# When a product group prefetches the raw weight blocks of the next group

A Trainium2 kernel in Tile, reviewed for correctness before it was run.

## The reference

~~~python
import math
import jax, jax.numpy as jnp
from jax import lax
import numpy as np
D_MODEL = 2048
BATCH = 1
SEQ = 1024
DEPTH = 1
PLE_DIM = 256
ATTN_WIDTH = D_MODEL // 2
POOL_WIDTH = D_MODEL - ATTN_WIDTH
HEAD_DIM = 64
N_HEADS = ATTN_WIDTH // HEAD_DIM
N_KV_HEADS = max(1, N_HEADS // 8)
KV_GROUP = N_HEADS // N_KV_HEADS
WINDOW = 128
BLOCK = WINDOW
POOL_WINDOWS = (2, 4, 8, 16)
N_POOL_GROUPS = len(POOL_WINDOWS)
POOL_GROUP_DIM = POOL_WIDTH // N_POOL_GROUPS
REL_BUCKETS = 32
REL_MAX_DIST = 128
LN_EPS = 1e-5
DEEPNORM_ALPHA = (2.0 * DEPTH) ** 0.25
DEEPNORM_BETA = (8.0 * DEPTH) ** -0.25
Q_COLS = N_HEADS * HEAD_DIM
KV_COLS = N_KV_HEADS * HEAD_DIM
SPLIT_SIZES = (Q_COLS, KV_COLS, KV_COLS, ATTN_WIDTH, POOL_WIDTH, POOL_WIDTH)
SPLIT_POINTS = tuple(int(c) for c in np.cumsum(SPLIT_SIZES)[:-1])
IN_COLS = int(sum(SPLIT_SIZES))
kernel_name = "hymba_swa_sink_pool_deepnorm"
def t5_causal_bucket(dist):
    max_exact = REL_BUCKETS // 2
    d = jnp.maximum(dist, 0)
    d_f = jnp.maximum(d, 1).astype(jnp.float32)
    large = max_exact + (jnp.log(d_f / max_exact) / math.log(REL_MAX_DIST / max_exact)
                         * (REL_BUCKETS - max_exact)).astype(jnp.int32)
    large = jnp.minimum(large, REL_BUCKETS - 1)
    return jnp.where(d < max_exact, d, large)
def band_geometry():
    qq = jnp.arange(BLOCK)[:, None]
    kk = jnp.arange(2 * BLOCK)[None, :]
    dist = qq + BLOCK - kk
    in_window = (dist >= 0) & (dist < WINDOW)
    return dist, in_window
def layer_norm(x, gain, bias):
    xf = x.astype(jnp.float32)
    mu = jnp.mean(xf, axis=-1, keepdims=True)
    var = jnp.mean(jnp.square(xf - mu), axis=-1, keepdims=True)
    y = (xf - mu) * lax.rsqrt(var + LN_EPS)
    return (y * gain.astype(jnp.float32) + bias.astype(jnp.float32)).astype(x.dtype)
def banded_sink_attention(q, k, v, sinks, bias_hqk, valid):
    B, S, _ = q.shape
    nblk = S // BLOCK
    qb = q.reshape(B, nblk, BLOCK, N_KV_HEADS, KV_GROUP, HEAD_DIM)
    pad = ((0, 0), (BLOCK, 0), (0, 0))
    kp = jnp.pad(k, pad).reshape(B, nblk + 1, BLOCK, N_KV_HEADS, HEAD_DIM)
    vp = jnp.pad(v, pad).reshape(B, nblk + 1, BLOCK, N_KV_HEADS, HEAD_DIM)
    kb = jnp.concatenate([kp[:, :-1], kp[:, 1:]], axis=2)
    vb = jnp.concatenate([vp[:, :-1], vp[:, 1:]], axis=2)
    scale = 1.0 / math.sqrt(HEAD_DIM)
    scores = jnp.einsum('bnqhgd,bnkhd->bnhgqk', qb, kb).astype(jnp.float32) * scale
    scores = scores + bias_hqk[None, None]
    scores = jnp.where(valid[None, :, None, None], scores, -1e30)
    s_sink = sinks.astype(jnp.float32).reshape(N_KV_HEADS, KV_GROUP)[None, None, :, :, None, None]
    m = jnp.maximum(jnp.max(scores, axis=-1, keepdims=True), s_sink)
    e = jnp.exp(scores - m)
    denom = jnp.sum(e, axis=-1, keepdims=True) + jnp.exp(s_sink - m)
    probs = (e / denom).astype(v.dtype)
    out = jnp.einsum('bnhgqk,bnkhd->bnqhgd', probs, vb)
    return out.reshape(B, S, N_HEADS * HEAD_DIM)
def multiscale_pool(u, w_pool, pool_scale):
    B, S, _ = u.shape
    ug = u.reshape(B, S, N_POOL_GROUPS, POOL_GROUP_DIM).astype(jnp.float32)
    cs = jnp.cumsum(ug, axis=1)
    t = jnp.arange(S)
    means = []
    for g, w in enumerate(POOL_WINDOWS):
        c = cs[:, :, g]
        lagged = jnp.pad(c[:, :S - w], ((0, 0), (w, 0), (0, 0)))
        count = jnp.minimum(t + 1, w).astype(jnp.float32)[None, :, None]
        means.append((c - lagged) / count)
    pooled = jnp.stack(means, axis=2)
    diff = (pooled - ug).astype(u.dtype)
    mixed = jnp.einsum('bsgc,gcd->bsgd', diff, w_pool)
    return mixed.reshape(B, S, POOL_WIDTH) * pool_scale
def hybrid_layer(x, p_i, w_in, b_in, w_out, sinks, w_pool, pool_scale, w_ple, w_gate_ple,
                 ln_gain, ln_bias, bias_hqk, valid):
    h = jnp.einsum('bsd,dc->bsc', x, w_in) + b_in
    q, k, v, g_attn, u_pool, g_pool = jnp.split(h, SPLIT_POINTS, axis=-1)
    a = banded_sink_attention(q, k, v, sinks, bias_hqk, valid) * jax.nn.silu(g_attn)
    b = multiscale_pool(u_pool, w_pool, pool_scale) * jax.nn.silu(g_pool)
    mix = jnp.einsum('bsc,cd->bsd', jnp.concatenate([a, b], axis=-1), w_out)
    ple = jax.nn.sigmoid(jnp.einsum('bsd,de->bse', x, w_gate_ple)) * jnp.einsum('bsp,pd->bsd', p_i, w_ple)
    return layer_norm(DEEPNORM_ALPHA * x + mix + ple, ln_gain, ln_bias)
def setup_inputs(seed: int = 0) -> dict:
    key = jax.random.key(seed)
    ks = jax.random.split(key, 14)
    f32 = jnp.float32
    x = jax.random.normal(ks[0], (BATCH, SEQ, D_MODEL), f32)
    p = jax.random.normal(ks[1], (DEPTH, BATCH, SEQ, PLE_DIM), f32)
    w_in = jax.random.normal(ks[2], (DEPTH, D_MODEL, IN_COLS), f32) * D_MODEL ** -0.5
    b_in = jax.random.normal(ks[3], (DEPTH, IN_COLS), f32) * 0.02
    w_out = jax.random.normal(ks[4], (DEPTH, D_MODEL, D_MODEL), f32) * (D_MODEL ** -0.5 * DEEPNORM_BETA)
    attn_sinks = jax.random.normal(ks[5], (DEPTH, N_HEADS), f32) * 0.5
    rel_bias = jax.random.normal(ks[6], (REL_BUCKETS, N_HEADS), f32) * 0.1
    w_pool = jax.random.normal(ks[7], (DEPTH, N_POOL_GROUPS, POOL_GROUP_DIM, POOL_GROUP_DIM), f32) * POOL_GROUP_DIM ** -0.5
    pool_scale = 1.0 + 0.1 * jax.random.normal(ks[8], (DEPTH, POOL_WIDTH), f32)
    w_ple = jax.random.normal(ks[9], (DEPTH, PLE_DIM, D_MODEL), f32) * PLE_DIM ** -0.5
    w_gate_ple = jax.random.normal(ks[10], (DEPTH, D_MODEL, D_MODEL), f32) * D_MODEL ** -0.5
    ln_gain = 1.0 + 0.02 * jax.random.normal(ks[11], (DEPTH, D_MODEL), f32)
    ln_bias = 0.02 * jax.random.normal(ks[12], (DEPTH, D_MODEL), f32)
    return {"x": x, "p": p, "w_in": w_in, "b_in": b_in, "w_out": w_out,
            "attn_sinks": attn_sinks, "rel_bias": rel_bias, "w_pool": w_pool,
            "pool_scale": pool_scale, "w_ple": w_ple, "w_gate_ple": w_gate_ple,
            "ln_gain": ln_gain, "ln_bias": ln_bias}
def reference(x, p, w_in, b_in, w_out, attn_sinks, rel_bias, w_pool, pool_scale, w_ple,
              w_gate_ple, ln_gain, ln_bias):
    S = x.shape[1]
    nblk = S // BLOCK
    dist, in_window = band_geometry()
    bias_hqk = jnp.transpose(rel_bias[t5_causal_bucket(dist)], (2, 0, 1)).astype(jnp.float32)
    bias_hqk = bias_hqk.reshape(N_KV_HEADS, KV_GROUP, BLOCK, 2 * BLOCK)
    k_pos = (jnp.arange(nblk) * BLOCK - BLOCK)[:, None, None] + jnp.arange(2 * BLOCK)[None, None, :]
    valid = in_window[None] & (k_pos >= 0)
    for i in range(DEPTH):
        x = hybrid_layer(x, p[i], w_in[i], b_in[i], w_out[i], attn_sinks[i], w_pool[i],
                         pool_scale[i], w_ple[i], w_gate_ple[i], ln_gain[i], ln_bias[i],
                         bias_hqk, valid)
    return x
_drawn_inputs = setup_inputs
def setup_inputs(seed=0):
    import zlib
    import numpy as np
    out = dict(_drawn_inputs(seed))
    spreads = {}
    factors = {'b_in': 8.0,
     'attn_sinks': 61.315,
     'rel_bias': 26.333,
     'pool_scale': 3.58,
     'ln_gain': 8.44,
     'ln_bias': 8.442}
    for name, (base, spread) in spreads.items():
        noise = np.random.default_rng([zlib.crc32(name.encode()), seed]).standard_normal(out[name].shape)
        drawn = base * np.exp(spread * noise) if base else spread * noise
        out[name] = __import__('jax').numpy.asarray(drawn.astype(out[name].dtype))
    for name, factor in factors.items():
        out[name] = (out[name] * factor).astype(out[name].dtype)
    return out
~~~

## The kernel before

This version deadlocked:

~~~text
DeadlockException: Deadlock detected!
Tile raw_130_249 (needed by I-275, InstDMACopy from kernel.py::80) is waiting for a slot of tag 'raw' of pool 'r' (bufs=6); all of that tag's slots are held by raw_126_245, raw_128_247, raw_138_257, raw_139_258, raw_140_261, raw_141_262.
Tile b11h_294_1125 (needed by I-1127, InstTensorCopy from kernel.py::147) is waiting for a slot of tag 'b11h' of pool 'x' (bufs=1); all of that tag's slots are held by b11h_166_323.
Tile b21h_300_1143 (needed by I-1145, InstTensorCopy from kernel.py::147) is waiting for a slot of tag 'b21h' of pool 'x' (bufs=1); all of that tag's slots are held by b21h_168_333.
Tile b22h_338_1363 (needed by I-1365, InstTensorCopy from kernel.py::147) is waiting for a slot of tag 'b22h' of pool 'x' (bufs=1); all of that tag's slots are held by b22h_216_635.
If the tiles on a line above must be live at the same time, raise bufs= for their tag or give some of them another tag.
  line 811, in kernel: with tile.TileContext(nc) as tc:
~~~

~~~python
from contextlib import ExitStack
import numpy as np
import concourse.bass as bass
import concourse.tile as tile
from concourse import mybir
from concourse.masks import make_identity
F32 = mybir.dt.float32
F32R = mybir.dt.float32r
AF = mybir.ActivationFunctionType
ALU = mybir.AluOpType
PSUM = bass.MemoryType.PSUM
DRAM = bass.MemoryType.DRAM
P = 128
T = 512
H = 4 * P
D = 2048
NB = 16
ALPHA = 2.0 ** 0.25
EPS = 1e-5
NEG = -1e30
Q0, KB, VB, GA0, U0, GP0 = 0, 8, 9, 10, 18, 26
C_BIN, C_PS, C_G, C_B, C_SINK, C_HEAD, C_N = 0, 34, 42, 58, 74, 138, 202
UNITS = {"p1": "b11", "p2": "b21", "p6": "t2", "p5": "t1", "p7": "t3", "p3": "b22", "p4": "t4"}
ALONE = ("p1", "p2", "p6", "p5", "p7", "p3", "p4")
BESIDE = ("p1", "p2", "p5", "p6", "p7", "p3", "p4")
PLAIN = ("a11", "a12", "a21", "a22")
BANKS = ("qa", "qb"), ("qa", "qb"), ("sc", "sc")
F1, F2 = 768, 256
class Job:
    def __init__(self, w, b0, b1, half, first, done, tokens=2 * T, plain=False):
        self.w, self.b, self.half, self.first, self.done = w, (b0, b1), half, first, done
        self.tokens, self.plain = tokens, plain
class Layer:
    def __init__(self, ctx, tc, x, p, win, wgate, wout, wple, wpool, cst, rel, out):
        self.tc, self.nc = tc, tc.nc
        self.x, self.p, self.wple, self.wpool, self.rel, self.out = x, p, wple, wpool, rel, out
        self.win, self.wgate, self.wout = win, wgate, wout
        self.ctx = ctx
        self.dram = self.pool("dram", 1, space=DRAM)
        self.ps = self.pool("ps", 1, space=PSUM)
        self.fix = self.pool("fix", 1)
        self.sm = self.pool("sm", 3)
        self.wp = self.pool("w", 4)
        self.rp = self.pool("r", 6)
        self.sp = self.pool("s1", 2)
        self.clock = 0
        self.slot_n = T + 16
        self.todo = {}
        self.n = 0
        self.cst = self.fix.tile([P, C_N], F32, name="cst")
        self.cst_src = cst
        self.groups, self.seq = [], []
        self.raw, self.unit, self.part, self.s1 = {}, {}, {}, {}
        self.n_raw = self.n_split = self.n_used = 0
    def pool(self, n, b, ctx=None, **k):
        return (ctx or self.ctx).enter_context(self.tc.tile_pool(name=n, bufs=b, **k))
    def name(self, s):
        self.n += 1
        return f"{s}_{self.n}"
    def tile(self, pool, shape, tag, dt=F32, **k):
        return pool.tile(list(shape), dt, name=self.name(tag), tag=tag, **k)
    def slot(self, dt=F32):
        return self.tile(self.slots, [P, self.slot_n], "s", dt)
    def extra(self, dt=F32):
        return self.tile(self.extras, [P, T], "e", dt)
    def bank(self, tag, bufs, shape=(P, T)):
        return self.tile(self.ps, shape, tag, bufs=bufs)
    def scratch(self, s):
        n = self.name(s)
        return self.dram.tile([P, 2 * T], F32, name=n, tag=n)
    def c(self, i, n=1):
        return self.cst[:, i : i + n]
    def tt(self, out, a, b, op, eng=None):
        return (eng or self.nc.vector).tensor_tensor(out=out, in0=a, in1=b, op=op)
    def ident_act(self, out, a, bias=0.0, scale=1.0):
        self.nc.scalar.activation(out, a, AF.Identity, bias=bias, scale=scale)
    def lo(self, out, a, hi):
        self.tt(out, a, hi.bitcast(F32), ALU.subtract)
    def load(self, out, src):
        self.nc.sync.dma_start(out=out, in_=src)
        return out
    def fetch(self, src, extra=False):
        s = self.extra() if extra and self.extras else self.slot()
        return self.load(s[:, : src.shape[-1]], src)
    def split(self, src):
        n = src.shape[-1]
        hi, lo = self.slot(F32R)[:, :n], self.slot(F32R)[:, :n]
        self.nc.scalar.copy(out=hi, in_=src)
        self.lo(lo, src, hi)
        return hi, lo
    def after(self, n, fn):
        self.todo.setdefault(self.clock + n, []).append(fn)
    def tick(self):
        self.clock += 1
        for fn in self.todo.pop(self.clock, []):
            fn()
    def drain(self):
        while self.todo:
            self.tick()
    def mm3(self, ps, w, x, start, stop):
        (wh, wl), (xh, xl) = w, x
        mm = self.nc.tensor.matmul
        mm(ps, wh, xh, start=start, stop=False, skip_group_check=True)
        mm(ps, wh, xl, start=False, stop=False, skip_group_check=True)
        mm(ps, wl, xh, start=False, stop=stop, skip_group_check=True)
    def add(self, *jobs):
        order = PLAIN if jobs[0].plain else ALONE if len(jobs) == 1 else BESIDE
        self.groups.append((jobs, order))
        self.seq += [(j, o) for o in order for j in jobs]
    def load_raw(self, job):
        if id(job) not in self.raw:
            self.raw[id(job)] = [self.tile(self.rp, [P, 2 * H], "raw") for _ in range(2)]
            for i in range(2):
                self.load(self.raw[id(job)][i], job.w[job.b[i], job.half])
    def make_unit(self, i):
        job, o = self.seq[i]
        L, nc = self, self.nc
        self.load_raw(job)
        r0, r1 = self.raw[id(job)]
        a11, a12, a21, a22 = r0[:, :H], r0[:, H:], r1[:, :H], r1[:, H:]
        if o in ("p5", "p6") and id(job) not in self.s1:
            s1 = self.s1[id(job)] = self.tile(self.sp, [P, H], "s1")
            L.tt(s1, a21, a22, ALU.add, nc.gpsimd)
            L.tt(a21, a11, a21, ALU.subtract, nc.gpsimd)
            L.tt(a11, s1, a11, ALU.subtract, nc.gpsimd)
            L.tt(a12, a12, a11, ALU.subtract, nc.gpsimd)
        src = {"p1": a11, "p2": a12, "p5": self.s1.get(id(job)), "p6": a11, "p7": a21, "p3": a12, "p4": a22,
               "a11": a11, "a12": a12, "a21": a21, "a22": a22}[o]
        hi, lo = self.tile(self.wp, [P, H], "wh", F32R), self.tile(self.wp, [P, H], "wl", F32R)
        nc.scalar.copy(out=hi, in_=src)
        L.lo(lo, src, hi)
        self.unit[i] = (hi, lo)
        if o in ("p4", "a22"):
            self.raw[id(job)] = None
    def units_to(self, n):
        while self.n_split < min(n, len(self.seq)):
            self.make_unit(self.n_split)
            self.n_split += 1
    def take(self):
        i = self.n_used
        self.n_used += 1
        self.units_to(i + 4)
        return self.unit.pop(i)
    def split_unit(self, u, src):
        hi, lo = (self.tile(self.xp, [P, 4, self.F], f"{u}{s}", F32R) for s in "hl")
        for k in range(4):
            self.nc.scalar.copy(out=hi[:, k], in_=src[k])
            self.lo(lo[:, k], src[k], hi[:, k])
        self.x_set[u] = (hi, lo)
    def set_from(self, get, F, keep=None, first=None):
        r = {}
        def fetch(u, extra=0):
            h, k0 = int(u[2]) - 1, 4 * (int(u[1]) - 1)
            r[u] = [self.fetch(get(h, k0 + k), k < extra) for k in range(4)]
        def split(u):
            self.F = F
            self.split_unit(u, r[u])
        def s0():
            split("b11")
            if not first:
                fetch("b12", 4)
        def s1():
            split("b21")
            self.sub(r, "t1", "b12", "b11", "b11", keep)
            if not first:
                fetch("b22", 2)
        def s2():
            split("t1")
            self.sub(r, "t2", "b22", "t1", None if keep else "t1", keep)
        def s3():
            split("t2")
            self.sub(r, "t3", "b22", "b12", "b12", keep)
        def s4():
            split("t3")
            self.sub(r, "t4", "b21", "t2", "b21", keep)
        def begin():
            if first:
                first(fetch)
                return
            fetch("b11")
            fetch("b21")
        return [begin, s0, s1, s2, s3, s4, lambda: split("b22"), lambda: split("t4")]
    def sub(self, r, u, a, b, place, keep):
        out = []
        for k in range(4):
            x, y = r[a][k], r[b][k]
            o = r[place][k] if place else self.slot()[:, : x.shape[-1]]
            self.tt(o, x, y, ALU.subtract, self.nc.gpsimd)
            if keep:
                self.load(keep[u][k], o)
            out.append(o)
        r[u] = out
    def set_kept(self, get, keep):
        r = {}
        def fetch(i):
            if i < 7:
                u = UNITS[BESIDE[i]]
                h, k0 = int(u[2:] or 1) - 1, 4 * (int(u[1]) - 1)
                r[u] = [self.fetch(keep[u][k] if u in keep else get(h, k0 + k)) for k in range(4)]
        def step(i):
            self.F = T
            u = UNITS[BESIDE[i]]
            self.split_unit(u, r.pop(u))
            fetch(i + 1)
        return [lambda: fetch(0)] + [lambda i=i: step(i) for i in range(7)]
    def load_part(self, job):
        if id(job) in self.part:
            return
        self.part[id(job)] = tiles = []
        for b in job.b:
            t = self.new_part(b)
            if job.first is not None:
                self.load(t, job.first(b))
                self.on_part(b, t)
            tiles.append(t)
    def gather(self, dst, ps, first):
        if first:
            self.nc.scalar.copy(out=dst, in_=ps)
        else:
            self.tt(dst, dst, ps, ALU.add)
    def run_group(self, g, steps=()):
        jobs, order = self.groups[g]
        ahead = [j for js, _ in self.groups[g + 1 : g + 2] for j in js]
        st = {}
        for i, job in enumerate(jobs):
            self.load_raw(job)
            self.load_part(job)
            st[job] = dict(tags=BANKS[i], out=self.part.pop(id(job)))
        for j in ahead:
            self.load_raw(j)
        for step in steps[:2]:
            step()
        for i, o in enumerate(order):
            for step in steps[i + 2 : i + 3]:
                step()
            for job in jobs:
                self.product(job, o, st[job])
                if i == 3 and job is jobs[-1]:
                    for j in ahead[:1]:
                        if j.plain == job.plain and j.tokens == job.tokens:
                            self.load_part(j)
                self.tick()
    def product(self, job, o, s):
        first = job.first is None
        c11, c12, c21, c22 = (t[:, h] for t in s["out"] for h in range(2))
        ta, tb = s["tags"]
        wh, wl = self.take()
        xh, xl = self.x_set[UNITS[o]]
        n = xh.shape[-1]
        if o in ("p1", "p2", "p5"):
            s[o] = self.bank(ta if o == "p1" else tb, 2)[:, :n]
        ps = s["p5" if o == "p3" else o if o in s else "p1"]
        for k in range(4):
            f = slice(k * P, (k + 1) * P)
            self.mm3(ps, (wh[:, f], wl[:, f]), (xh[:, k], xl[:, k]), k == 0 and o in s, k == 3)
        if o in ("p1", "p2"):
            self.gather(c11, ps, first and o == "p1")
        elif o == "p5":
            self.gather(c22, ps, first)
        elif o == "p6":
            self.gather(c12, ps, first)
        elif o == "p7":
            self.gather(c22, ps, False)
        elif o == "p3":
            self.gather(c12, ps, False)
        else:
            self.gather(c21, ps, first)
            for b, t in zip(job.b, s["out"]):
                job.done(b, t)
    def run_plain(self, g):
        (job,), order = self.groups[g]
        self.load_raw(job)
        self.load_part(job)
        for js, _ in self.groups[g + 1 : g + 2]:
            self.load_raw(js[0])
        tiles = self.part.pop(id(job))
        for i in range(2):
            ps = self.bank(BANKS[0][i], 2)[:, :F2]
            for u in range(2):
                wh, wl = self.take()
                for k in range(4):
                    f = slice(k * P, (k + 1) * P)
                    self.mm3(ps, (wh[:, f], wl[:, f]), self.x_plain(4 * u + k), u + k == 0, u + k == 4)
                if u:
                    self.tt(tiles[i], tiles[i], ps, ALU.add)
                    job.done(job.b[i], tiles[i])
                self.tick()
    def k_build(self, g, src):
        nc = self.nc
        s, o = slice(64 * g, 64 * g + 64), slice(64 - 64 * g, 128 - 64 * g)
        for h in range(2):
            kf = src[h]
            self.ident_act(kf[s], kf[s], self.c(C_BIN + KB)[s])
            kh, kl = self.kk[h] = tuple(self.tile(self.kv, [P, T], f"k{i}{h}", F32R) for i in "hl")
            for d in (s, o):
                nc.scalar.copy(out=kh[d], in_=kf[s])
            for d in (s, o):
                self.lo(kl[d], kf[s], kh[s])
    def v_build(self, g, src):
        nc = self.nc
        def build(h):
            vf = src[h]
            ps = self.bank("tr", 1, (P, 4, 2, 64))
            for i in range(4):
                nc.tensor.transpose(ps[:, i].rearrange("p g d -> p (g d)"), vf[:, i * P : (i + 1) * P], self.ident)
            v = self.vv[h] = self.tile(self.kv, [P, 4, P], f"v{h}", F32R)
            nc.scalar.copy(out=v[:, :, 0:64], in_=ps[:, :, g])
            self.lo(v[:, :, 64:128], ps[:, :, g], v[:, :, 0:64])
        for h in range(2):
            self.ident_act(src[h], src[h], self.c(C_BIN + VB))
            self.after(2 + h, lambda h=h: build(h))
    def queries(self, j, c):
        self.ident_act(c, c, self.b8[:, j : j + 1], 0.125)
        self.load(self.qd[j], c.rearrange("p h t -> p (h t)"))
    def heads(self, h, j):
        nc, g = self.nc, j // 4
        st = self.tile(self.sm, [P, 64], "st")
        mx, neg, sk, den, rec = (st[:, 8 * i : 8 * i + 8] for i in range(5))
        qs, sc, pt, pv, pre, bias = [], {}, {}, {}, [], []
        def begin():
            rq = self.fetch(self.qd[j][:, h * T : h * T + T])
            bias.append(self.slot()[:, :T].rearrange("p (e k) -> p e k", e=2))
            self.load(bias[0], self.rel[j])
            qs.extend([self.slot(F32R), self.slot(F32R)])
            a, b = slice(0, 64), slice(64, 128)
            nc.scalar.copy(out=qs[0][a, :T], in_=rq[a, :T])
            self.lo(qs[0][b, :T], rq[a, :T], qs[0][a, :T])
            nc.scalar.copy(out=qs[1][b, :T], in_=rq[b, :T])
            self.lo(qs[1][a, :T], rq[b, :T], qs[1][b, :T])
        def k0(bq):
            return P if h == 0 and bq == 0 else 0
        def score(bq):
            sc[bq] = self.slot()[:, :T].rearrange("p (e k) -> p e k", e=2)
            ps = self.bank("sc", 2, (P, 2, 256))
            z = k0(bq)
            if bq:
                win = [(h, (bq - 1) * P, 0, 2 * P)]
            else:
                win = ([(0, 3 * P, 0, P)] if h else []) + [(h, 0, P, P)]
            for e in range(2):
                q = qs[e][:, bq * P : (bq + 1) * P]
                for hh, o, at, n in win:
                    for i, kk in enumerate(self.kk[hh]):
                        nc.tensor.matmul(ps[:, e, at : at + n], q, kk[:, o : o + n], start=i == 0, stop=i == 1)
            for e in range(2):
                nc.vector.tensor_tensor_reduce(
                    out=sc[bq][:, e, z:], in0=ps[:, e, z:], in1=bias[0][:, e, z:], op0=ALU.add, op1=ALU.max, scale=1.0,
                    scalar=self.c(C_SINK + 8 * j + 2 * bq + e), accum_out=mx[:, 2 * bq + e : 2 * bq + e + 1])
        def shift():
            nc.vector.tensor_scalar(out=neg, in0=mx, scalar1=-1.0, scalar2=None, op0=ALU.mult)
            self.tt(sk, self.c(C_SINK + 8 * j, 8), neg, ALU.add)
            nc.scalar.activation(sk, sk, AF.Exp)
        def softmax(bq):
            z, h2 = k0(bq), slice(2 * bq, 2 * bq + 2)
            for e in range(2):
                i = 2 * bq + e
                nc.scalar.activation(sc[bq][:, e, z:], sc[bq][:, e, z:], AF.Exp, bias=neg[:, i : i + 1],
                                     accum_out=den[:, i : i + 1])
            self.tt(den[:, h2], den[:, h2], sk[:, h2], ALU.add)
            nc.vector.reciprocal(out=rec[:, h2], in_=den[:, h2])
            old, cur = sc[bq][:, :, 0:P], sc[bq][:, :, P:]
            if z == 0:
                self.tt(cur, old, cur, ALU.add, nc.gpsimd)
            for e in range(2):
                i = 2 * bq + e
                nc.gpsimd.tensor_scalar(out=cur[:, e], in0=cur[:, e], scalar1=rec[:, i : i + 1],
                                        scalar2=1.0, op0=ALU.mult, op1=ALU.mult)
        def trans(bq):
            ps = self.bank("tr", 1)
            for i in range(2):
                for e in range(2):
                    o = (2 * i + e) * P
                    nc.tensor.transpose(ps[:, o : o + P], sc[bq + i][:, e, P:], self.ident)
            hi, lo = self.slot(), self.slot()
            nc.scalar.copy(out=hi.bitcast(F32R)[:, :T], in_=ps)
            self.tt(lo[:, :T], ps, hi[:, :T], ALU.subtract)
            for i, a in enumerate((hi, lo)):
                for side in range(2):
                    o = self.slot(F32R)
                    a4, o4 = (t[:, :T].rearrange("p (c q) -> p c q", c=4) for t in (a, o))
                    sign = 1 if side else -1
                    nc.gpsimd.affine_select(out=o4, in_=a4, pattern=[[0, 4], [sign, P]], compare_op=ALU.is_ge, fill=0.0,
                                            base=0 if side else -1, channel_multiplier=-sign)
                    pt[bq // 2, side, i] = o
        def value(bq):
            if bq % 2 == 0:
                pv[0] = self.bank("pv", 1, (P, 2, 2, P))
            ps = pv[0]
            z = k0(bq) // P
            o = 256 * (bq % 2)
            ms = [(s, i) for s in range(z, 2) for i in range(2)]
            for s, i in ms:
                b = 4 * h + bq - 1 + s
                nc.tensor.matmul(ps[:, bq % 2], self.vv[b // 4][:, b % 4], pt[bq // 2, s, i][:, o : o + 256],
                                 start=(s, i) == ms[0], stop=(s, i) == ms[-1])
            if bq % 2 == 1:
                if not pre:
                    pre.append(self.slot())
                low = self.slot()
                low = low[0:64, :T].rearrange("p (b e q) -> p b e q", b=2, e=2)
                nc.scalar.copy(out=low, in_=ps[64:128])
                f = slice((bq - 1) * P, (bq + 1) * P)
                for e in range(2):
                    o = pre[0][64 * e : 64 * e + 64, f].rearrange("p (b q) -> p b q", b=2)
                    self.tt(o, ps[0:64, :, e], low[:, :, e], ALU.add)
            if bq == 3:
                self.load(self.pre[j][:, h * T : h * T + T], pre[0][:, :T])
        begin()
        for bq in range(4):
            self.after(3 + bq, lambda bq=bq: score(bq))
        self.after(8, shift)
        for bq in range(4):
            self.after(9 + bq // 2, lambda bq=bq: softmax(bq))
            self.after(20 + 4 * (bq // 2) + bq % 2, lambda bq=bq: value(bq))
        for bq in (0, 2):
            self.after(14 + 2 * bq, lambda bq=bq: trans(bq))
    def gate_attn(self, j, c):
        nc = self.nc
        nc.scalar.activation(c, c, AF.Silu, bias=self.c(C_BIN + GA0 + j))
        for h in range(2):
            f = slice(h * T, h * T + T)
            pre = self.fetch(self.pre[j][:, f])
            self.tt(pre, pre, c[:, h], ALU.mult, nc.gpsimd)
            self.load(self.cc[j][:, f], pre)
    def gate_pool(self, j, c):
        nc = self.nc
        nc.scalar.activation(c, c, AF.Silu, bias=self.c(C_BIN + GP0 + j))
        self.load(self.sgp[j], c.rearrange("p h t -> p (h t)"))
    def pool_u(self, j, c):
        nc, g = self.nc, j // 2
        w = 2 << g
        out = []
        for h in range(2):
            u = self.slot()
            if h == 0:
                nc.gpsimd.memset(u[:, 0:16], 0.0)
            else:
                self.ident_act(u[:, 0:16], c[:, 0, T - 16 :], self.c(C_BIN + U0 + j))
            self.ident_act(u[:, 16:], c[:, h], self.c(C_BIN + U0 + j))
            cur, d, first = u, 1, 1
            while d < w:
                nxt = self.slot()
                end = 2 * d == w
                f = 16 if end else first
                self.tt(nxt[:, f:], cur[:, f:], cur[:, f - d : T + 16 - d], ALU.add, nc.gpsimd)
                cur, d = nxt, 2 * d
                first = first + d
            if h == 0:
                self.tt(cur[:, 16 : 16 + 16], cur[:, 16 : 16 + 16], self.c(C_HEAD + 16 * g, 16), ALU.mult, nc.gpsimd)
            nc.vector.scalar_tensor_tensor(out=cur[:, 16:], in0=cur[:, 16:], scalar=1.0 / w, in1=u[:, 16:],
                                           op0=ALU.mult, op1=ALU.subtract)
            out.append(self.split(cur[:, 16:]))
        self.diff[j] = out
        if j % 2:
            self.after(4, lambda: self.mix(g))
    def mix(self, g):
        nc = self.nc
        f = slice((g % 2) * T, (g % 2) * T + T)
        wh, wl = (t.rearrange("p (k d) -> p k d", k=2) for t in self.split(self.fetch(self.wpool[g // 2][:, f])))
        for h in range(2):
            for e in range(2):
                ps = self.bank("sc", 2)
                for k in range(2):
                    s = slice(e * P, (e + 1) * P)
                    self.mm3(ps, (wh[:, k, s], wl[:, k, s]), self.diff[2 * g + k][h], k == 0, k == 1)
                j = 2 * g + e
                sg = self.fetch(self.sgp[j][:, h * T : h * T + T])
                nc.vector.scalar_tensor_tensor(out=sg, in0=ps, scalar=self.c(C_PS + j), in1=sg, op0=ALU.mult, op1=ALU.mult)
                self.load(self.cc[8 + j][:, h * T : h * T + T], sg)
    def embed_in(self):
        self.pp = {}
        for h in range(2):
            for k in range(2):
                r = self.fetch(self.p[h][:, k])
                hi, lo = ((self.extra if 4 * h + 2 * k + i < 6 else self.slot)(F32R)[:, :T] for i in range(2))
                self.nc.scalar.copy(out=hi, in_=r)
                self.lo(lo, r, hi)
                self.pp[h, k] = (hi, lo)
    def embed_w(self, i):
        if i < 8:
            f = slice((i % 2) * T, (i % 2) * T + T)
            self.we[i] = [t.rearrange("p (b k m) -> p b k m", b=2, k=2) for t in self.split(self.fetch(self.wple[i // 2][:, f]))]
    def embed(self, j, c):
        nc = self.nc
        nc.scalar.activation(c, c, AF.Sigmoid)
        def rest(h):
            ps = self.bank("sc", 2)
            for k in range(2):
                self.mm3(ps, tuple(t[:, j % 2, k] for t in self.we[j // 2]), self.pp[h, k], k == 0, k == 1)
            xx = self.fetch(self.xb(h, j))
            self.tt(c[:, h], c[:, h], ps, ALU.mult)
            nc.vector.scalar_tensor_tensor(out=c[:, h], in0=xx, scalar=ALPHA, in1=c[:, h], op0=ALU.mult, op1=ALU.add)
            if h:
                self.load(self.r[j], c.rearrange("p h t -> p (h t)"))
        for h in range(2):
            self.after(1 + 2 * (j % 2) + h, lambda h=h: rest(h))
        if j % 2:
            self.after(1, lambda: self.embed_w(j // 2 + 1))
    def xb(self, h, k):
        return self.x[h, k // 2][:, k % 2]
    def norm_begin(self, n, at, new):
        return dict(n=n, at=at, new=new, d={}, first=[], s=None, low=set(),
                    cut=[(i, min(i + T, n)) for i in range(0, n, T)])
    def norm_add(self, L, j, d):
        L["d"][j] = d
        if j in L["low"]:
            self.tt(L["sum"], L["sum"], d, ALU.add)
            self.norm_square(L, d)
            return
        L["first"].append(d)
        k = len(L["first"])
        if k == 2:
            L["sum"] = L["new"]("sum")
            self.tt(L["sum"], L["first"][0], d, ALU.add)
        elif 2 < k <= 4:
            self.tt(L["sum"], L["sum"], d, ALU.add)
        if L["s"] is not None:
            self.tt(d, d, L["s"], ALU.subtract)
            self.tt(L["sum"], L["sum"], d, ALU.add)
            self.norm_square(L, d)
    def norm_lower(self, L, j, d):
        if L["s"] is not None:
            self.tt(d, d, L["s"], ALU.subtract)
            L["low"].add(j)
    def norm_square(self, L, d):
        if "sq" not in L:
            L["sq"] = L["new"]("sq")
            self.nc.scalar.activation(L["sq"], d, AF.Square)
            return
        q = L["new"]("q")
        self.nc.scalar.activation(q, d, AF.Square)
        self.tt(L["sq"], L["sq"], q, ALU.add, self.nc.gpsimd)
    def norm_spread(self, L, out, w, src):
        for i, e in L["cut"]:
            ps = self.bank("sc", 2)[:, : e - i]
            self.nc.tensor.matmul(ps, w, src[:, i:e], start=True, stop=True)
            self.nc.scalar.copy(out=out[:, i:e], in_=ps)
    def norm_shift(self, L):
        nc = self.nc
        m4 = L["new"]("q").bitcast(F32R)
        nc.scalar.copy(out=m4, in_=L["sum"])
        sh = L["new"]("sh")
        self.norm_spread(L, sh, self.ones4, m4)
        L["s"] = sh
        nc.vector.scalar_tensor_tensor(out=L["sum"], in0=sh, scalar=-4.0, in1=L["sum"], op0=ALU.mult, op1=ALU.add)
        for i, d in enumerate(L["first"]):
            self.tt(d, d, sh, ALU.subtract)
            if i >= 4:
                self.tt(L["sum"], L["sum"], d, ALU.add)
            self.norm_square(L, d)
    def norm_mean(self, L):
        nc, n = self.nc, L["n"] // P
        ps = self.bank("pv", 1, (P, 16))
        for i, a in enumerate((L["sum"], L["sq"])):
            for b in range(n):
                nc.tensor.matmul(ps[:, n * i + b : n * i + b + 1], a[:, b * P : (b + 1) * P], self.mean[:, 0:1],
                                 start=True, stop=True)
        L["m"] = L["new"]("sh")
        self.norm_spread(L, L["m"], self.mean, L["sum"])
        st = self.tile(self.sm, [P, 64], "st")
        mom, msq, var, L["rstd"] = st[:, : 2 * n], st[:, 16 : 16 + n], st[:, 24 : 24 + n], st[:, 32 : 32 + n]
        nc.vector.tensor_copy(out=mom, in_=ps[:, : 2 * n])
        self.tt(msq, mom[:, :n], mom[:, :n], ALU.mult)
        nc.vector.scalar_tensor_tensor(out=var, in0=mom[:, n:], scalar=EPS, in1=msq, op0=ALU.add, op1=ALU.subtract)
        self.tt(L["rstd"], var, self.mhalf[:, :n], ALU.pow, nc.gpsimd)
    def norm_scale(self, L):
        nc, n = self.nc, L["n"] // P
        dg = L["new"]("q")
        for b in range(n):
            f = slice(b * P, b * P + P)
            nc.scalar.activation(dg[:, f], self.ident, AF.Copy, scale=L["rstd"][:, b : b + 1])
        L["a"] = L["new"]("sum")
        self.norm_spread(L, L["a"], self.ones, dg)
    def norm_out(self, L, j, e1=None, e2=None):
        d = L["d"].pop(j)
        self.tt(d, d, L["m"], ALU.subtract, e1)
        self.tt(d, d, L["a"], ALU.mult, e2)
        self.ident_act(d, d, self.c(C_B + j), self.c(C_G + j))
        for i, e in L["cut"]:
            h, f = divmod(L["at"] + i, T)
            self.load(self.out[h, j][:, f : f + e - i], d[:, i:e])
    def run(self):
        nc, tc, fix = self.nc, self.tc, self.fix
        warm = fix.tile([P, 256], F32R, name="warm")
        nc.vector.memset(warm.bitcast(F32), 0.0)
        wps = self.bank("tr", 1)[:, :256]
        for i in range(14):
            nc.tensor.matmul(wps, warm[:, :P], warm, start=True, stop=True)
        hid = [self.scratch("h") for _ in range(34)]
        gat = [self.scratch("g") for _ in range(NB)]
        self.qd = [self.scratch("q") for _ in range(8)]
        self.pre = [self.scratch("pre") for _ in range(8)]
        self.sgp = [self.scratch("sgp") for _ in range(8)]
        self.r = [self.scratch("r") for _ in range(NB)]
        kvd = {b: self.scratch("kv") for b in (KB, VB)}
        co = [self.scratch("co") for _ in range(NB)]
        self.cc = [self.scratch("cc") for _ in range(NB)]
        kept = {u: [self.dram.tile([P, T], F32, name=f"{u}{k}", tag=f"{u}{k}") for k in range(4)] for u in ("t1", "t2", "t3", "t4")}
        self.diff, self.we, self.kk, self.vv, self.x_set = {}, {}, {}, {}, {}
        win, wgate, wout = self.win, self.wgate, self.wout
        pairs = lambda b, n: [(b + 2 * i, b + 2 * i + 1) for i in range(n)]
        flat = lambda c: c.rearrange("p h t -> p (h t)")
        halves = lambda t: t.rearrange("p (h t) -> p h t", h=2)
        store = lambda w: hid if w is win else gat
        qkv = [(win, *p) for p in [(KB, VB)] + pairs(Q0, 4)]
        ga, gp, u = ([(win, *p) for p in pairs(b, 4)] for b in (GA0, GP0, U0))
        rest = gp + u + ga[:1] + [(wgate, *p) for p in pairs(0, 8)] + ga[1:]
        def keep(where):
            return lambda b, c: self.load(where[b], flat(c))
        def kept_part(where):
            return lambda b: halves(where[b])
        def finish(b, c):
            if b in (KB, VB):
                self.load(kvd[b], flat(c))
            else:
                self.queries(b - Q0, c)
        def consume(w):
            def done(b, c):
                if w is wgate:
                    self.embed(b, c)
                elif b >= GP0:
                    self.gate_pool(b - GP0, c)
                elif b >= U0:
                    self.pool_u(b - U0, c)
                else:
                    self.gate_attn(b - GA0, c)
            return done
        def jobs(todo, half, first, done, tokens=2 * T):
            return [Job(w, b0, b1, half, first(w), done(w), tokens) for w, b0, b1 in todo]
        s1 = jobs(qkv, 0, lambda w: None, lambda w: keep(hid))
        s2 = jobs(qkv, 1, lambda w: kept_part(hid), lambda w: finish)
        s2 += jobs(rest, 1, lambda w: None, lambda w: keep(store(w)))
        s3 = jobs(rest, 0, lambda w: kept_part(store(w)), consume)
        mixed = [(wout, *p) for p in pairs(0, 8)]
        s4 = jobs(mixed, 1, lambda w: kept_part(self.r), lambda w: keep(co))
        s5 = jobs(mixed, 0, lambda w: lambda b: co[b][:, :F1].rearrange("p (h t) -> p h t", h=2), lambda w: lambda b, c: self.norm_first(b, c), F1)
        s6 = [Job(w, b0, b1, 0, lambda b: co[b][:, F1:], lambda b, c: self.norm_second(b, c), F2, plain=True) for w, b0, b1 in mixed]
        self.add(*s1[:3])
        self.add(*s1[3:])
        for s in (s2, s3, s4, s5):
            self.add(*s[:2])
            for j in s[2:-2]:
                self.add(j)
            self.add(*s[-2:])
        for j in s6:
            self.add(j)
        n2, n3, n4, n5 = (len(s) - 2 for s in (s2, s3, s4, s5))
        most = ExitStack()
        self.slots = self.pool("slots", 12, most, reuse_waits="tile")
        self.xp = self.pool("x", 1, most, reuse_waits="tile")
        self.pp_ = self.pool("p", 6, most, reuse_waits="tile")
        over = ExitStack()
        self.extras = self.pool("e", 6, over, reuse_waits="tile")
        def new_part(b):
            return self.tile(self.pp_, [P, 2, T], "part")
        self.new_part = new_part
        self.on_part = lambda b, t: None
        xs = [lambda h, k, k0=k0: self.xb(h, k0 + k) for k0 in (0, 8)]
        for job in s1[:3]:
            self.raw[id(job)] = [self.tile(self.rp, [P, 2 * H], "raw") for _ in range(2)]
        def piece(job, t, f):
            self.load(self.raw[id(job)][t][:, f], job.w[job.b[t], job.half][:, f])
        lo, up, all_ = slice(0, H), slice(H, 2 * H), slice(0, 2 * H)
        def first(fetch):
            piece(s1[0], 0, lo)
            fetch("b11")
            piece(s1[1], 0, lo)
            piece(s1[2], 0, lo)
            piece(s1[0], 0, up)
            fetch("b21")
            piece(s1[1], 0, up)
            piece(s1[2], 0, up)
            fetch("b12", 4)
            for job in s1[:3]:
                piece(job, 1, all_)
            fetch("b22", 2)
            self.load(self.cst, self.cst_src)
            self.units_to(4)
        self.run_group(0, self.set_from(xs[0], T, kept, first))
        self.ident = fix.tile([P, P], F32, name="ident")
        make_identity(nc, self.ident)
        self.ones4 = fix.tile([P, P], F32R, name="ones4")
        nc.gpsimd.memset(self.ones4.bitcast(F32), 1.0 / 512)
        self.ones = fix.tile([P, P], F32, name="ones")
        nc.gpsimd.memset(self.ones, 1.0)
        self.mean = fix.tile([P, P], F32, name="mean")
        nc.gpsimd.memset(self.mean, 1.0 / D)
        self.mhalf = fix.tile([P, 8], F32, name="mhalf")
        nc.gpsimd.memset(self.mhalf, -0.5)
        self.b8 = fix.tile([P, 8], F32, name="b8")
        nc.gpsimd.tensor_scalar(out=self.b8, in0=self.c(C_BIN, 8), scalar1=0.125, scalar2=1.0, op0=ALU.mult, op1=ALU.mult)
        self.run_group(1)
        g = 2
        self.run_group(g, self.set_from(xs[1], T))
        over.close()
        over = ExitStack()
        self.kv = self.pool("kv", 1, over, reuse_waits="tile")
        def build_kv(b, build, group):
            build(group, [self.fetch(kvd[b][:, h * T : h * T + T]) for h in range(2)])
        t = 8
        self.after(1, lambda: build_kv(KB, self.k_build, 0))
        self.after(2, lambda: build_kv(VB, self.v_build, 0))
        for i in range(16):
            self.after(t + 10 * i, lambda i=i: self.heads(i % 2, i // 2))
        self.after(t + 70 + 8, lambda: build_kv(KB, self.k_build, 1))
        self.after(t + 70 + 26, lambda: build_kv(VB, self.v_build, 1))
        for i in range(1, n2):
            self.run_group(g + i)
        g += n2
        for i in range(n3):
            if i == 4:
                over.close()
                over = ExitStack()
                self.extras = self.pool("e2", 6, over, reuse_waits="tile")
            if self.groups[g + i + 1][0][0].b[0] == 0 and i < n3 - 1:
                self.after(1, self.embed_in)
                self.after(2, lambda: self.embed_w(0))
            self.run_group(g + i, () if i else self.set_kept(xs[0], kept))
        g += n3
        pooled = self.set_from(lambda h, k: self.cc[8 + k][:, h * T : h * T + T], T)
        for i in range(n4):
            self.run_group(g + i, () if i else pooled)
        g += n4
        self.drain()
        over.close()
        most.close()
        tail = ExitStack()
        half = F1 // 2
        pool = lambda n, b: self.pool(n, b, tail, reuse_waits="tile")
        self.slots, lns, self.xp, de, dd = pool("slots1", 18), pool("ln", 1), pool("x1", 1), pool("de", 8), pool("dd", 8)
        self.slot_n, self.extras = half, None
        self.new_part = lambda b: self.tile(dd if b < 8 else de, [P, 2, F1 // 2], "d")
        one = self.norm_begin(F1, 0, lambda kind: self.tile(lns, [P, F1], kind, bufs=2 if kind == "q" else 1))
        self.on_part = lambda b, t: self.norm_lower(one, b, flat(t))
        self.norm_first = lambda b, c: self.norm_add(one, b, flat(c))
        attended = self.set_from(lambda h, k: self.cc[k][:, h * half : h * half + half], half)
        for i in range(n5):
            if i == 1:
                self.after(2, lambda: self.norm_shift(one))
            self.run_group(g + i, () if i else attended)
        g += n5
        hi, lo = ([self.tile(self.xp, [P, 4, half], f"{u}{s}", F32R).rearrange("p k t -> p (k t)") for u in ("b11", "b21")] for s in "hl")
        for k in range(8):
            r = self.fetch(self.cc[k][:, F1:])
            f = slice((k % 4) * F2, (k % 4) * F2 + F2)
            nc.scalar.copy(out=hi[k // 4][:, f], in_=r)
            self.lo(lo[k // 4][:, f], r, hi[k // 4][:, f])
        self.x_plain = lambda k: tuple(t[k // 4][:, (k % 4) * F2 : (k % 4) * F2 + F2] for t in (hi, lo))
        rest_ = [self.tile(self.xp, [P, 4, half], u).rearrange("p k t -> p (k t)") for u in ("t1h", "t1l", "t2h", "t2l")]
        cell = lambda i: rest_[i // 6][:, (i % 6) * F2 : (i % 6) * F2 + F2]
        self.new_part = lambda b: cell(b)
        turn = {"sum": [16, 17], "sq": [18], "sh": [19, 20], "q": [21, 22]}
        def new(kind):
            turn[kind].append(turn[kind].pop(0))
            return cell(turn[kind][-1])
        two = self.norm_begin(F2, F1, new)
        self.on_part = lambda b, t: self.norm_lower(two, b, t)
        self.norm_second = lambda b, c: self.norm_add(two, b, c)
        self.after(1, lambda: self.norm_mean(one))
        self.after(2, lambda: self.norm_scale(one))
        for j in range(NB):
            self.after(4 + 7 * j // 4, lambda j=j: self.norm_out(one, j, nc.gpsimd if j % 2 else None, nc.gpsimd if j % 4 == 3 else None))
        for i in range(8):
            if i == 2:
                self.after(1, lambda: self.norm_shift(two))
            self.run_plain(g + i)
        self.drain()
        self.norm_mean(two)
        self.norm_scale(two)
        for j in range(NB):
            e = nc.gpsimd if j % 3 == 2 else None
            self.norm_out(two, j, e, e)
        tail.close()
def _bucket(d):
    large = 16 + (np.log(np.float32(max(d, 1)) / np.float32(16)) / np.float32(np.log(8.0)) * np.float32(16)).astype(np.int32)
    return d if d < 16 else min(int(large), 31)
def _blocks(w):
    return np.ascontiguousarray(w.reshape(2, 8, P, -1, P).transpose(3, 0, 2, 1, 4)).reshape(-1, 2, P, 1024)
def _layout(x, p, w_in, b_in, w_out, attn_sinks, rel_bias, w_pool, pool_scale, w_ple, w_gate_ple, ln_gain, ln_bias):
    a = {}
    a["x"] = x[0].reshape(2, T, 8, 2, P).transpose(0, 2, 4, 3, 1)
    a["p"] = p[0, 0].reshape(2, T, 2, P).transpose(0, 3, 2, 1)
    a["win"] = _blocks(w_in[0])
    a["wgate"] = _blocks(w_gate_ple[0])
    a["wout"] = _blocks(w_out[0])
    a["wple"] = w_ple[0].reshape(2, P, 4, 4, P).transpose(2, 1, 3, 0, 4).reshape(4, P, 1024)
    a["wpool"] = w_pool[0].reshape(2, 2, 2, P, 256).transpose(0, 3, 1, 2, 4).reshape(2, P, 1024)
    head = np.ones((4, 16), np.float32)
    for g in range(4):
        w = 2 << g
        head[g, : w - 1] = [w / (t + 1) for t in range(w - 1)]
    sinks = np.broadcast_to(attn_sinks[0].reshape(8, 1, 2), (8, 4, 2)).reshape(1, 64)
    a["cst"] = np.concatenate([
        b_in[0].reshape(-1, P).T, pool_scale[0].reshape(-1, P).T, ln_gain[0].reshape(-1, P).T,
        ln_bias[0].reshape(-1, P).T, np.broadcast_to(sinks, (P, 64)), np.broadcast_to(head.reshape(1, 64), (P, 64))], axis=1)
    row = np.full((16, 383), NEG, np.float32)
    row[:, 128:256] = rel_bias[[_bucket(d) for d in range(127, -1, -1)]].T
    rel = np.stack([row[:, 127 - q : 383 - q] for q in range(P)])
    a["rel"] = rel.reshape(P, 8, 2, 256).transpose(1, 0, 2, 3)
    return {k: np.ascontiguousarray(v) for k, v in a.items()}
def build(nc, tc, a, out):
    with ExitStack() as ctx:
        Layer(ctx, tc, a["x"], a["p"], a["win"], a["wgate"], a["wout"], a["wple"], a["wpool"], a["cst"], a["rel"], out).run()
def kernel(**inputs):
    import concourse.bacc as _bacc
    from concourse.bass_utils import run_bass_kernel_spmd as _run
    arrays = _layout(**{k: np.asarray(v) for k, v in inputs.items()})
    nc = _bacc.Bacc("TRN2", target_bir_lowering=False, num_devices=1, dynamic_dma_scratch_size=1024)
    a = {k: nc.dram_tensor(f"in_{k}", v.shape, F32, kind="ExternalInput").ap() for k, v in arrays.items()}
    out = nc.dram_tensor("out_0", (2, NB, P, T), F32, kind="ExternalOutput").ap()
    with tile.TileContext(nc) as tc:
        build(nc, tc, a, out)
    r = _run(nc, [{f"in_{k}": v for k, v in arrays.items()}], core_ids=[0])
    o = r.results[0]["out_0"]
    return np.ascontiguousarray(o.transpose(0, 3, 1, 2)).reshape(1, 1024, D)
~~~

## The change

Each product group of the Winograd-style matmul prefetches the raw weight blocks of the group that follows. The change moves that prefetch from the start of the group to just after its third round of products, behind the group's own loads. The opening group of three jobs, whose blocks arrive in pieces inside its first step, can then claim all six `raw` slots before the next group asks for any. Later groups keep the same prefetch at a later point.

~~~diff
--- before.py
+++ after.py
@@ -225,17 +225,18 @@
         for i, job in enumerate(jobs):
             self.load_raw(job)
             self.load_part(job)
             st[job] = dict(tags=BANKS[i], out=self.part.pop(id(job)))
-        for j in ahead:
-            self.load_raw(j)
         for step in steps[:2]:
             step()
         for i, o in enumerate(order):
             for step in steps[i + 2 : i + 3]:
                 step()
             for job in jobs:
                 self.product(job, o, st[job])
+                if i == 2 and job is jobs[-1]:
+                    for j in ahead:
+                        self.load_raw(j)
                 if i == 3 and job is jobs[-1]:
                     for j in ahead[:1]:
                         if j.plain == job.plain and j.tokens == job.tokens:
                             self.load_part(j)
~~~

## The check

The check is the build for the chip, then a run in the instruction-level simulator with its race detector on. The run must end, and the outputs must be finite and agree with the reference within bounds. The ways it can end:

A. it passes
B. a data race: two accesses to the same memory (SBUF, PSUM or DRAM) that nothing orders, a PSUM bank conflict among them
C. a semaphore race: a wait that different increments can meet, or an increment or clear that is not ordered with a wait and can change what the wait sees
D. deadlock or hang: instructions wait on each other for ever, whether the build finds the cycle, the simulator stops, or the run times out
E. NaN or inf turns up in an output or on the way
F. wrong values: finite, but they differ from the reference by more than the check allows
G. a read of memory that was never written or still holds another tile's data, or an access out of bounds
H. the build refuses the kernel: no space, an operand or instruction that the hardware rules do not allow, or a check of the builder such as low-precision accumulation
I. the chip stops the program with an error

## The review, before the run

**Raw weight slots (the cause of the reported deadlock).** `self.rp` has six slots. In group 0 the raw tiles are created by hand, but they are first written by `piece(...)` inside `first`, which is `steps[0]`. Before the change, `load_raw(j)` for group 1 ran ahead of `steps[:2]`. Group 1 took four slots and two pieces took the rest, so job 2's first tile had none.

Now the first writes come in the order j0r0, j1r0, j2r0, j0r1, j1r1, j2r1, which is exactly six. Group 1's four tiles come after product index 8.

At that point `units_to(i + 4)` has made units 0 to 11, so p7, p3 and p4 of group 0 still have to read the raws. The four loads wait:
- r0 of the three jobs frees after the p3 units 15, 16 and 17.
- j0's r1 frees after unit 18, its p4.

Those units need `wh`/`wl` slots, freed by matmuls on earlier units, and `x_set` tiles from group 0's own steps. None of this needs a group 1 raw, so there is no cycle. Unit 21 is the first reader of group 1's raws and is made at take 18, after its load is issued.

**Other group boundaries.** Group 1 to group 2 asks for 4+4 raws against six slots. Two are free once group 0 ends, and the other two wait on group 1's own p3 units. A single group followed by a single group needs 2+2. The lookahead is three units, so no unit of the next group is made before `i == 2` in a seven-product group. `make_unit` also calls `load_raw` itself. `run_plain` keeps its own prefetch, and the last F1 group loads the first plain job's raws.

**Group 0, remaining tags.**
- `s` (12 slots): b11 4, b21 4, b22 2, then t2 4. The last two t2 tiles reuse t1[0] and t1[1], whose split, store and subtract all come earlier in the code.
- `e` (6 slots): b12 4 plus b22 2.
- `part` (6 slots): three jobs of two. Group 1 writes four and prefetches two for group 2, after group 0's stores.
- `s1` (2 slots): job 2's tile waits only for job 0's p5 unit.
- `x` (1 slot per tag): group 2's tiles wait on group 1's reads, all earlier. The `b11h`, `b21h` and `b22h` lines in the old message were consequences of the stall.

**PSUM.** `qa` 2, `qb` 2, `sc` 2, `tr` 1 and `pv` 1 make eight banks. The third job's p5 takes p2's `sc` bank after its gather. p6, p7 and p4 continue on p1's bank and p3 on p5's, with no new start. The Trainium skill's "PSUM — Partial Sum Buffer" allows a synchronised mid-accumulation read. No second group shares those banks.

**Attention slots, the place that deserves the least trust.** Heads begin every 10 ticks and live 25. When one begins, older heads hold 8 `pt` and 4 `sc`: 12 of 12. Its loads wait for `value(0)` and `value(1)`, whose matmuls need only `pv` and `vv`. A blocked `low` is freed by the next head's transposes, which need only the free `tr` bank. The `v_build` at tick 104 also drains, since `hi` and `lo` empty `tr` first. `set_kept` tiles can always be split. No cycle found.

**Space.** The first phase sums to about 226.7 kB per partition and the tail to about 228.0 kB. The limit is about 224 KiB less the 1024-byte scratch, about 228,200 bytes. It fits narrowly and is not changed by this diff.

**Values.** The combinations are right: c11=P1+P2, c12=P1+P6+P5+P3, c22=P5+P1+P6+P7, and c21 uses the negated t4. `BESIDE` matches the split order of the steps. The sink enters the maximum, so exponents stay at or below zero. Columns skipped in block 0 are never read.

**Ordering.** All loads and stores go through tracked tiles. The two `piece` halves are disjoint. No semaphore is written by hand.

Chances: A 0.82, B 0.02, C 0.01, D 0.07, E 0.01, F 0.03, G 0.01, H 0.02, I 0.01.
Forecast: A

## The result

The version deadlocked.

~~~text
DeadlockException: Deadlock detected!
Tile part_1834_8970 (needed by I-8971, InstDMACopy from kernel.py::80) is waiting for a slot of tag 'part' of pool 'p' (bufs=6); all of that tag's slots are held by part_1699_8347, part_1700_8349, part_1775_8628, part_1776_8630, part_1801_8781, part_1802_8783.
Tile e_2140_10700 (needed by I-10701, InstDMACopy from kernel.py::80) is waiting for a slot of tag 'e' of pool 'e2' (bufs=6); all of that tag's slots are held by e_1740_8493, e_1741_8494, e_1743_8499, e_1744_8500, e_1746_8505, e_1747_8506.
Tile s_1756_8536 (needed by I-8538, InstTensorTensor from kernel.py::74) is waiting for a slot of tag 's' of pool 'slots' (bufs=12); all of that tag's slots are held by s_1713_8420, s_1714_8421, s_1720_8436, s_1721_8437, s_1727_8453, s_1728_8454, s_1734_8469, s_1735_8470, s_1749_8511, s_1750_8512, s_1754_8533, s_1755_8535.
Tile wh_1869_9163 (needed by I-9165, InstTensorCopy from kernel.py::130) is waiting for a slot of tag 'wh' of pool 'w' (bufs=4); all of that tag's slots are held by wh_1841_9013, wh_1853_9079, wh_1858_9108, wh_1864_9141.
Tile raw_1959_9692 (needed by I-9694, InstDMACopy from kernel.py::80) is waiting for a slot of tag 'raw' of pool 'r' (bufs=6); all of that tag's slots are held by raw_1860_9125, raw_1861_9126, raw_1893_9314, raw_1894_9315, raw_1926_9503, raw_1927_9504.
Tile s1_1939_9575 (needed by I-9576, InstTensorTensor from kernel.py::74) is waiting for a slot of tag 's1' of pool 's1' (bufs=2); all of that tag's slots are held by s1_1873_9197, s1_1906_9386.
If the tiles on a line above must be live at the same time, raise bufs= for their tag or give some of them another tag.
  line 812, in kernel: with tile.TileContext(nc) as tc:
~~~

## The repair

A later version passed the same check. Against the failing version:

~~~diff
--- before.py
+++ after.py
@@ -82,9 +82,9 @@
     def fetch(self, src, extra=False):
         s = self.extra() if extra and self.extras else self.slot()
         return self.load(s[:, : src.shape[-1]], src)
-    def split(self, src):
+    def split(self, src, extra=False):
         n = src.shape[-1]
-        hi, lo = self.slot(F32R)[:, :n], self.slot(F32R)[:, :n]
+        hi, lo = ((self.extra if extra else self.slot)(F32R)[:, :n] for _ in range(2))
         self.nc.scalar.copy(out=hi, in_=src)
         self.lo(lo, src, hi)
         return hi, lo
@@ -450,7 +450,7 @@
                 self.tt(cur[:, 16 : 16 + 16], cur[:, 16 : 16 + 16], self.c(C_HEAD + 16 * g, 16), ALU.mult, nc.gpsimd)
             nc.vector.scalar_tensor_tensor(out=cur[:, 16:], in0=cur[:, 16:], scalar=1.0 / w, in1=u[:, 16:],
                                            op0=ALU.mult, op1=ALU.subtract)
-            out.append(self.split(cur[:, 16:]))
+            out.append(self.split(cur[:, 16:], 2 * (j % 2) + h < 3))
         self.diff[j] = out
         if j % 2:
             self.after(4, lambda: self.mix(g))
@@ -538,7 +538,7 @@
             self.nc.scalar.copy(out=out[:, i:e], in_=ps)
     def norm_shift(self, L):
         nc = self.nc
-        m4 = L["new"]("q").bitcast(F32R)
+        m4 = L["new"]("m4")
         nc.scalar.copy(out=m4, in_=L["sum"])
         sh = L["new"]("sh")
         self.norm_spread(L, sh, self.ones4, m4)
@@ -709,7 +709,7 @@
             self.run_group(g + i)
         g += n2
         for i in range(n3):
-            if i == 4:
+            if i == 3:
                 over.close()
                 over = ExitStack()
                 self.extras = self.pool("e2", 6, over, reuse_waits="tile")
@@ -731,7 +731,8 @@
         self.slots, lns, self.xp, de, dd = pool("slots1", 18), pool("ln", 1), pool("x1", 1), pool("de", 8), pool("dd", 8)
         self.slot_n, self.extras = half, None
         self.new_part = lambda b: self.tile(dd if b < 8 else de, [P, 2, F1 // 2], "d")
-        one = self.norm_begin(F1, 0, lambda kind: self.tile(lns, [P, F1], kind, bufs=2 if kind == "q" else 1))
+        one = self.norm_begin(F1, 0, lambda kind: self.tile(lns, [P, F1], "q" if kind == "m4" else kind, F32R if kind == "m4" else F32,
+                                                                     bufs=2 if kind in ("q", "m4") else 1))
         self.on_part = lambda b, t: self.norm_lower(one, b, flat(t))
         self.norm_first = lambda b, c: self.norm_add(one, b, flat(c))
         attended = self.set_from(lambda h, k: self.cc[k][:, h * half : h * half + half], half)
@@ -752,6 +753,8 @@
         self.new_part = lambda b: cell(b)
         turn = {"sum": [16, 17], "sq": [18], "sh": [19, 20], "q": [21, 22]}
         def new(kind):
+            if kind == "m4":
+                return self.slot(F32R)[:, :F2]
             turn[kind].append(turn[kind].pop(0))
             return cell(turn[kind][-1])
         two = self.norm_begin(F2, F1, new)
~~~

## Which parts matter

Each of these was run through the same check:

- only the part of the repair at lines 541 to 541 (from `m4 = L["new"]("q").bitcast(F32R)`) of the failing version: was refused by the build ("AssertionError: matmul: lhsT has dtype dt.float32r and rhs dt.float32; when either input is float32 or float32r both must have the same dtype (the compiler back end fails NEFF generation with NCC_IBIR034 "Mixing of 32-bit and non-32-bit Matmult inputs not supported"); tensor_copy one operand into a tile of the other's dtype /   line 96, in tick: fn() /   line 740, in <lambda>: self.after(2, lambda: self.norm_shift(one))")
- the repair without its part at lines 541 to 541 (from `m4 = L["new"]("q").bitcast(F32R)`) of the failing version: was refused by the build ("DOES NOT COMPILE: [INTERNAL_ERROR] [NCC_INLA001] Unhandled exception with message: === BIR verification failed === / Reason: Instruction output is consumed by FP32r matmult I-13457 but is not rounded to FP32r / Instruction: I-13458")
- the repair without its part at lines 712 to 712 (from `if i == 4:`) of the failing version: was refused by the build ("AssertionError: assertion failed: !self.released /   line 87, in split: hi, lo = ((self.extra if extra else self.slot)(F32R)[:, :n] for _ in range(2)) /   line 87, in <genexpr>: hi, lo = ((self.extra if extra else self.slot)(F32R)[:, :n] for _ in range(2))")
- the repair without its part at lines 734 to 734 (from `one = self.norm_begin(F1, 0, lambda kind: self.tile(lns, [P, F1], kind`) of the failing version: was refused by the build ("AssertionError: matmul: lhsT has dtype dt.float32r and rhs dt.float32; when either input is float32 or float32r both must have the same dtype (the compiler back end fails NEFF generation with NCC_IBIR034 "Mixing of 32-bit and non-32-bit Matmult inputs not supported"); tensor_copy one operand into a tile of the other's dtype /   line 96, in tick: fn() /   line 740, in <lambda>: self.after(2, lambda: self.norm_shift(one))")
- only the part of the repair at lines 85 to 87 (from `def split(self, src):`) of the failing version: deadlocked, as before
- only the part of the repair at lines 712 to 712 (from `if i == 4:`) of the failing version: deadlocked, as before

## Why

The deadlock is over the twelve `s` slots, in code that the diff does not touch. It lies in the third phase, where the last pooling group meets the start of the embedding.

**Who holds the slots.** The counter behind `self.name` places the tiles.
- For `w` = 16, `pool_u` takes one `u`, four `nxt` and the `hi`/`lo` of `self.split(cur[:, 16:])`. That is seven names per half.
- The holders 1713/1714, 1720/1721, 1727/1728 and 1734/1735 are therefore the four pairs of `diff[6]` and `diff[7]`. They fill 8 slots, and only `mix(3)` frees them.
- The next group, attention-gate group i = 7, makes `wh`, `wl` and a bank for p1 (1736 to 1738). Then `embed_in` runs.
- The six held `e2` tiles, 1740 to 1747, are three of its pairs. The fourth pair goes to `self.slot`, as 1749/1750. It lives until the embeds have read it.
- p2 takes 1751 to 1753. Then `embed_w(0)` runs: fetch 1754, `hi` 1755, `lo` 1756.

The count is 8 + 2 + 1 + 1 = 12, and the `lo` 1756 is the thirteenth. It is the waiter in the message, an InstTensorTensor from `tt`.

**Why nothing frees a slot.** `pool_u(7)` runs in the last product at clock c and schedules `self.after(4, lambda: self.mix(g))`, so `mix(3)` runs at c+4. That product's tick makes the clock c+1. `self.after(1, self.embed_in)` and `self.after(2, lambda: self.embed_w(0))` then run at c+2 and c+3.

The first slot of `mix(3)` is thus later in code order than 1756. Tiles of one tag get slots in the order of their first writes, so `mix(3)` waits behind 1756. Tile 1756 waits for a holder: the diff pairs need `mix(3)`, the `embed_in` pair needs embeds that read `we`, 1754 is read by the blocked subtract itself, and 1755 also feeds the embeds.

Delaying `embed_w` alone would not help. `mix(3)` would still need 8 + 2 + 3 = 13 (not run).

The waits on `part` and `e2` follow from this. Tiles 1699/1700 are the gate group's parts, whose `gate_attn` needs a later `s` slot. The `e2` holders are the embedding tiles. The `wh`, `raw` and `s1` waiters are also later in code order and fit a knock-on stall.

**The diff.** The old stall at I-275 is gone, so the build reached a second one. The lines behind it are the same in both versions. That the earlier version also contained it is read from the code, not run.

**The repair.**
- `split(..., extra)` and the call with `2 * (j % 2) + h < 3` put three of the four diff pairs into the six `extras` slots. The diffs then hold 2 `s` slots, not 8. `mix(3)` can get its tiles although the `embed_in` extras wait for the diff extras.
- `if i == 3:` opens `e2` before the first pooling group, i = 3. Without it the build stops on `!self.released`. Alone it still deadlocks, as does the new `split` signature alone.

This cures the cycle rather than silencing the check.

The `m4` lines (541, 734 and the branch in `new`) have nothing to do with the deadlock. The repair without line 541 got past it and was refused by BIR verification as not rounded to FP32r. That is a second fault, hidden behind the deadlock. Lines 541 and 734 belong together: 541 without 734 mixes float32 with float32r in a matmul, and 734 without 541 leaves the instruction output that is not rounded to FP32r.

**Not settled.** No run isolates the `pool_u` call line. The runs do not say which instruction I-13458 is.

## On a chip

The build finds the cycle while allocating slots and produces no program, so this version does not reach a chip. The waits are truly unsatisfiable by the code's own order, and the Trainium skill's "Debugging Trainium Hangs" names an unsatisfiable set of dependencies as a cause of hangs.

## The review in hindsight

The review chose A and missed the deadlock. Its account of the `raw` slots held up: the stall it analysed does not reappear.

The step that went wrong is the paragraph "Attention slots, the place that deserves the least trust." It counted the right tag, twelve `s` slots, but only for `heads`, and ended the third phase with "`set_kept` tiles can always be split. No cycle found." That assumed no later phase presses on `s` as hard. `pool_u`, `mix`, `embed_in` and `embed_w` were never counted.

The code showed it. `self.diff[j] = out` keeps four tiles per call and eight per pair of calls. `embed_in` keeps two more in `self.slot`, and `embed_w` needs three at once. Comparing `after(4, ...)` for `mix` with `after(1, ...)` and `after(2, ...)` for the embedding, plus the one tick between them, puts both embedding steps ahead of `mix(3)`, which alone releases those eight.

It also passed over `m4 = L["new"]("q").bitcast(F32R)`, which feeds a float32r matmul. The runs show that the back end would have refused this once the deadlock was gone.

## What to carry to other kernels

When a change removes one deadlock, the build can simply reach the next one, so count the slots of every phase and not only those near the diff or in the old message. For each shared tag, list the tiles that stay live across deferred callbacks, convert all `after(n, ...)` calls to absolute ticks, and check that the step that releases slots does not queue behind one that needs them. A repair that moves tiles to another pool must also see that the pool is open at the first use. Faults of other kinds, here an instruction output not rounded to FP32r, can wait behind a deadlock.
